# A change to a kernel

A Trainium2 kernel in raw Bass. Each change is traced through the code before it is run; then its result is given, and at the end why.

## The inputs

From the reference program:

~~~python
D_MODEL = 1024
BATCH = 1
SEQ = 256
DEPTH = 2
DEC_BATCH = 8
DEC_SEQ = 8
PAST_LEN = 256
PAGE_SIZE = 128
N_A_LAYERS = DEPTH // 2
N_B_LAYERS = DEPTH - N_A_LAYERS
A_HEADS = 8
A_DV = D_MODEL // A_HEADS
A_DK = A_DV // 2
A_HK = A_HEADS * A_DK
A_HV = A_HEADS * A_DV
A_PROJ = 2 * A_HK + 2 * A_HV + 2 * A_HEADS
MLSTM_CHUNK = 64
B_HEADS = 8
B_HD = D_MODEL // B_HEADS
B_HW = B_HEADS * B_HD
MOBA_BLOCK = 256
MOBA_TOPK = 3
PROMPT_Q_BLOCK = 16
D_FF = 2816
EPS = 1e-6
kernel_name = "yoco_mlstm_moba_macaron_step"
F32 = jnp.float32
_drawn_inputs = setup_inputs
def setup_inputs(seed: int = 0) -> dict:
    key = jax.random.key(seed)
    ks = jax.random.split(key, 24)
    n_pages = PAST_LEN // PAGE_SIZE
    n_pool = (DEC_BATCH * n_pages * 5) // 4
    nrm = jax.random.normal
    x_prompt = nrm(ks[0], (BATCH, SEQ, D_MODEL), F32)
    x_sample = nrm(ks[1], (DEC_BATCH, DEC_SEQ, D_MODEL), F32)
    state_c = 0.1 * nrm(ks[2], (N_A_LAYERS, DEC_BATCH, A_HEADS, A_DK, A_DV), F32)
    state_n = 0.1 * nrm(ks[3], (N_A_LAYERS, DEC_BATCH, A_HEADS, A_DK), F32)
    state_m = 0.5 * nrm(ks[4], (N_A_LAYERS, DEC_BATCH, A_HEADS), F32)
    cache_k = nrm(ks[5], (n_pool, PAGE_SIZE, B_HEADS, B_HD), F32)
    cache_v = nrm(ks[6], (n_pool, PAGE_SIZE, B_HEADS, B_HD), F32)
    page_table = jax.random.permutation(ks[7], n_pool)[:DEC_BATCH * n_pages].reshape(DEC_BATCH, n_pages).astype(jnp.int32)
    g_norm = 1.0 + 0.02 * nrm(ks[8], (DEPTH, 3, D_MODEL), F32)
    w_ffn_in = nrm(ks[9], (DEPTH, 2, D_MODEL, 2 * D_FF), F32) * D_MODEL ** -0.5
    w_ffn_out = nrm(ks[10], (DEPTH, 2, D_FF, D_MODEL), F32) * D_FF ** -0.5
    w_in_a = nrm(ks[11], (N_A_LAYERS, D_MODEL, A_PROJ), F32) * D_MODEL ** -0.5
    b_gate_a = jnp.concatenate([0.1 * nrm(ks[12], (N_A_LAYERS, A_HEADS), F32),
                                3.0 + 0.1 * nrm(ks[13], (N_A_LAYERS, A_HEADS), F32)], axis=-1)
    g_head_a = 1.0 + 0.02 * nrm(ks[14], (N_A_LAYERS, A_HV), F32)
    w_out_a = nrm(ks[15], (N_A_LAYERS, A_HV, D_MODEL), F32) * A_HV ** -0.5
    g_kv = 1.0 + 0.02 * nrm(ks[16], (D_MODEL,), F32)
    w_kv = nrm(ks[17], (D_MODEL, 2 * B_HW), F32) * D_MODEL ** -0.5
    w_q_b = nrm(ks[18], (N_B_LAYERS, D_MODEL, B_HW), F32) * D_MODEL ** -0.5
    w_out_b = nrm(ks[19], (N_B_LAYERS, B_HW, D_MODEL), F32) * B_HW ** -0.5
    g_final = 1.0 + 0.02 * nrm(ks[20], (D_MODEL,), F32)
    return {"x_prompt": x_prompt, "x_sample": x_sample, "state_c": state_c, "state_n": state_n,
            "state_m": state_m, "cache_k": cache_k, "cache_v": cache_v, "page_table": page_table,
            "g_norm": g_norm, "w_ffn_in": w_ffn_in, "w_ffn_out": w_ffn_out, "w_in_a": w_in_a,
            "b_gate_a": b_gate_a, "g_head_a": g_head_a, "w_out_a": w_out_a, "g_kv": g_kv,
            "w_kv": w_kv, "w_q_b": w_q_b, "w_out_b": w_out_b, "g_final": g_final}
def setup_inputs(seed=0):
    import zlib
    import numpy as np
    out = dict(_drawn_inputs(seed))
    spreads = {}
    factors = {'g_head_a': 5.491, 'g_kv': 8.074, 'g_final': 8.649}
    for name, (base, spread) in spreads.items():
        noise = np.random.default_rng([zlib.crc32(name.encode()), seed]).standard_normal(out[name].shape)
        drawn = base * np.exp(spread * noise) if base else spread * noise
        out[name] = __import__('jax').numpy.asarray(drawn.astype(out[name].dtype))
    for name, factor in factors.items():
        out[name] = (out[name] * factor).astype(out[name].dtype)
    return out
~~~

## The kernel

This version passes the check below. Parts that the changes do not touch are left out, as marked.

~~~python
from contextlib import ExitStack
import concourse.bass as bass
from concourse import mybir
D = 1024
KT = D // 128
TP, NB, TS = 256, 8, 8
NS = NB * TS
T = TP + NS
FF = 2816
FK = FF // 128
HALF = FK // 2
H = 8
DK, DV = 64, 128
HP = H // 2
PAST, PAGE = 256, 128
NPG = PAST // PAGE
# ... lines 17 to 20 left out
RAW = 4
QKV_UNITS, O_UNITS = 8, 4
# ... lines 23 to 30 stand in the diff
def slopes():
    return [2.0 ** (-8.0 * (h + 1) / H) for h in range(H)]
class Chain:
    def __init__(self, eng, sem):
        self.eng, self.sem, self.n = eng, sem, 0
# ... lines 36 to 39 left out
def trunk_program(nc, w_in, w_out, w_a, w_oa, w_kv, w_q, w_ob, w_gate, x_in, par_in, con_in, row_in,
                  c0_in, n0_in, kc_in, vc_in, pt_in,
                  y_out, k_out, v_out, cp_out, cs_out, np_out, ns_out, m_out):
# ... lines 43 to 46 left out
    with ctx:
        def sb(name, shape, dt=f32, where=ctx):
            return where.enter_context(nc.sbuf_tensor(name, shape, dt))
        def sem(name):
            return ctx.enter_context(nc.semaphore(name))
# ... lines 52 to 64 left out
        pp = work[:, 0:768].rearrange("p (s k) -> p s k", s=2)
        pt = work[:, 768:1536].rearrange("p (s k) -> p s k", s=2)
# ... lines 67 to 72 stand in the diff
        pages = sb("pages", [1, NB * NPG], i32)
        mhalf = sb("mhalf", [128, 3])
        with ExitStack() as ov:
            with ExitStack() as own:
                qT = sb("qT", [128, HP, T], f32, own)
                kT = sb("kT", [128, HP, 384], f32, own)
# ... lines 79 to 85 stand in the diff
                fa = sb("fa", [8, T], f32, own)
# ... lines 87 to 101 stand in the diff
                ac_rhs = sb("ac_rhs", [8, 2, 4, H], f32, own)
                acb = sb("acb", [128, 4, H], f32, own)
                n0 = sb("n0", [NB, H, DK], f32, own)
                nn = sb("nn", [NB, H, DK], f32, own)
# ... lines 106 to 110 left out
            with ExitStack() as own:
# ... lines 112 to 115 left out
                ss = sb("ss", [128, 4, PAST + SLOT], f32, own)
                o_rows = sb("o_rows", [128, 4, DV], f32, own)
                st = sb("st", [128, 2, 6], f32, own)
# ... lines 119 to 125 stand in the diff
        s_x = [sem(f"x_loaded{m}") for m in range(KT)]
        s_n0 = sem("state_n_loaded")
# ... lines 128 to 155 left out
        cp_out_s = sem("prompt_state_stored")
# ... lines 157 to 163 left out
        rows_a = sem("rows_by_vector_done")
        rows_b = sem("rows_by_scalar_done")
        rows_t = sem("rows_transposed")
        cols_done = sem("columns_done")
# ... lines 168 to 173 left out
        tr_done = sem("transposes_done")
        tr_free = sem("transposes_evacuated")
# ... lines 176 to 181 stand in the diff
        p_done = sem("head_products_done")
        qm_done = sem("head_queries_spread")
# ... lines 184 to 186 left out
        cp_done = sem("prompt_state_copied")
# ... lines 188 to 194 left out
        ot_tr = sem("head_transposed")
# ... lines 196 to 222 left out
        at = 0
# ... lines 224 to 258 left out
        def _(sp):
            def slot_free(r):
                before = r - RAW
                if before >= 0 and cached_at(before) is None:
                    sp.wait_ge(lo_done, unit_at(before) + 1)
                elif before >= 0:
                    sp.wait_ge(kv_used, cached_at(before) + 1)
            def load(r, src, w):
                slot_free(r)
                sp.dma_start(raw[:, r % RAW, 0:w], src).then_inc(loaded[r % RAW], 16)
            def ffn(f):
                base = raw_of(U_FFN[f])
                for k in range(RAW):
                    load(base + k, w_in[f, k], PAIR)
                    if f == 0 and k == 0:
                        for m in range(KT):
                            sp.dma_start(x[:, m, :], x_in[:, m, :]).then_inc(s_x[m], 16)
                    if f == 0 and k == 1:
                        sp.dma_start(con[:, :], con_in).then_inc(s_con, 16)
                        sp.dma_start(row[:, :], row_in).then_inc(s_con, 16)
                        sp.dma_start(wg[:, :, :], w_gate).then_inc(s_con, 16)
                        sp.dma_start(pages[:, :], pt_in).then_inc(s_pg, 16)
                with sp.Fori(0, (FK - RAW) // RAW) as i:
                    for j in range(RAW):
                        sp.wait_ge(lo_done, i * RAW + (U_FFN[f] + j + 1))
                        sp.dma_start(raw[:, (base + j) % RAW, 0:PAIR],
# ... lines 285 to 290 left out
            sp.dma_start(par[:, :], par_in).then_inc(s_par, 16)
# ... lines 292 to 303 left out
            sp.wait_ge(s_pg, 16)
            def load_cache(c):
# ... lines 306 to 308 left out
                for j in range(NPG):
                    at = NPG * (c % NB) + j
                    page = sp.value_load(pages[0:1, at:at + 1], min_val=0, max_val=kc_in.shape[0] - 1)
                    sp.dma_start(raw[:, r % RAW, j * 1024:j * 1024 + 1024],
# ... lines 313 to 319 left out
            for m in range(KT):
                sp.wait_ge(y_done, m + 1)
# ... lines 322 to 328 stand in the diff
            def passes(out, wh, wl, mh, ml, first, last):
# ... lines 330 to 332 left out
            def chunk(out, s, c):
                for kt in range(KT):
                    mm = chunk_part(out, s, c, kt)
                return mm
# ... lines 337 to 342 left out
            def pair_unit(n, p, n_at, p_at, h_wait=None, between=None, added=None):
# ... lines 344 to 352 left out
                else:
                    for kt in range(KT):
# ... lines 355 to 357 left out
                        for c in range(2):
                            mm = chunk_part(bank[b + c][:, 0:T], n_at % 2, c, kt)
                    mm.then_inc(unit_done, 1)
# ... lines 361 to 367 left out
            def total(j):
                pe.wait_ge(sum_done, KT * (j + 1))
                if j == 0:
                    pe.wait_ge(s_con, 48)
# ... lines 372 to 374 left out
            def ffn(f, h_wait, between, behind=None):
# ... lines 376 to 384 left out
                def out_chunk(m, m_at, wait_hidden):
# ... lines 386 to 388 left out
                    for part in range(2):
                        pe.wait_ge(lo_done, m * 2 + (u + FK + part + 1))
                        s = (u + FK + part) % 2
                        for kt in range(HALF):
# ... lines 393 to 395 left out
                            mm = passes(out, w_hi[:, s, kt * 128:kt * 128 + 128],
                                        w_lo[:, s, kt * 128:kt * 128 + 128],
                                        f_hi[:, g, :], f_lo[:, g, :], g == 0, g == FK - 1)
                        mm.then_inc(unit_done, 1)
# ... lines 400 to 405 left out
            def turn_values(p, v_unit):
                pe.wait_ge(pair_free, p + 1)
                for c in range(2):
# ... lines 409 to 412 left out
                    for t in range(3):
                        w = 128 if t < 2 else NS
                        mm = pe.transpose(bank[4 + g % 2][0:w, t * 128:t * 128 + 128],
                                          v_st[:, v_unit % 2, c, t * 128:t * 128 + w], ident)
                    mm.then_inc(tr_done, 1)
            ffn(0, split_at_kt(0), lambda: total(0))
            def gates():
                total(1)
                pe.wait_ge(wgg_done, KT)
                for kt in range(KT):
                    mm = pe.matmul(bank[7][0:40, 0:T], wg[:, kt, :], x[:, kt, :],
                                   start=(kt == 0), stop=(kt == KT - 1))
                mm.then_inc(gates_mm, 1)
            def turn_rows():
                pe.wait_ge(rows_a, 1)
# ... lines 428 to 434 stand in the diff
                    mm = pe.matmul(bank[7][:, 0:32], row[:, R_HALF + 128 * half:R_HALF + 128 * half + 128],
                                   ac_rhs[:, half, :, :].rearrange("k a h -> k (a h)"),
                                   start=(half == 0), stop=(half == 1))
                mm.then_inc(acb_mm, 1)
            def turn_keys(t):
                if t < 2:
                    pe.wait_ge(cols_done, 3)
                else:
                    pe.wait_ge(kw_done, t - 1)
                w = 128 if t < 2 else NS
                for hp in range(HP):
                    mm = pe.transpose(bank[6 + t % 2][0:w, hp * 128:hp * 128 + 128],
                                      kT[:, hp, t * 128:t * 128 + w], ident)
                mm.then_inc(kt_tr, 1)
# ... lines 449 to 456 left out
            def head_scores(h):
                hp, r = h // 2, slice(64 * (h % 2), 64 * (h % 2) + 64)
# ... lines 459 to 469 stand in the diff
                          start=True, stop=True).then_inc(head_s, 1)
            def head_outputs(h):
                W = DV + 1
# ... lines 473 to 477 left out
                if h == 0:
                    pe.wait_ge(kw_done, 3)
# ... lines 480 to 497 stand in the diff
                                   v_tok[0:64, 2, h, 0:DV], start=True, stop=True)
                mm.then_inc(head_o, 1)
            def head_turn(h):
# ... lines 501 to 510 stand in the diff
            turn_values(P_A + 2, 0)
# ... lines 512 to 525 left out
            for h in range(H):
# ... lines 527 to 530 left out
                else:
                    pe.wait_ge(p_done, H)
                    for t in range(2):
                        pe.matmul(bank[4][0:1, :], ones[:, 0:1], kw[:, t, :], start=(t == 0), stop=(t == 1))
                    pe.matmul(bank[5][0:8, 0:8], con[0:64, C_LAST:C_LAST + 8], cols[0:64, 2, 64:72],
# ... lines 536 to 538 left out
            def gated_at_kt(kt):
                if kt == 2:
                    head_turn(H - 1)
# ... lines 542 to 548 stand in the diff
            units(U_KV, P_KV, 0, 1, h_wait=split_at_kt(4 * KT), between=lambda: total(3))
            pe.wait_ge(x_ready, 3 * KT)
# ... lines 551 to 566 left out
            def prompt_turn(h):
# ... lines 568 to 570 left out
                for i in range(3):
                    mm = pe.transpose(bank[6][:, i * 128:i * 128 + 128],
                                      pp[:, h % 2, i * 128:i * 128 + 128], ident)
                mm.then_inc(pr_t, 1)
            def prompt_outputs(h):
# ... lines 576 to 578 left out
                pe.matmul(bank[7][:, 0:256], v_tok[:, 0, h, 0:DV], pt[:, h % 2, 0:256], start=True, stop=False)
                pe.matmul(bank[7][:, 128:256], v_tok[:, 1, h, 0:DV], pt[:, h % 2, 256:384],
                          start=False, stop=True).then_inc(pr_o, 1)
            def new_scores(r):
                for k in range(QB):
                    h, t = QB * (r // 2) + k, TP + SLOT * (r % 2)
                    pe.matmul(bank[r][SLOT * k:SLOT * k + SLOT, PAST:PAST + SLOT], qa[:, h, t:t + SLOT],
                              k_all[:, h, t:t + SLOT], start=True, stop=False, skip_group_check=True)
            def cache_scores(b):
# ... lines 588 to 591 left out
                for h in range(H):
                    k, out = h % QB, bank[2 * (h // QB) + b // 4]
                    mm = pe.matmul(out[SLOT * k:SLOT * k + SLOT, 0:PAST], q_spread[:, h, b // 4, own],
                                   keys[:, :, h, :], start=False, stop=(b % 4 == 3), skip_group_check=True)
                mm.then_inc(kv_used, 1)
            def turn_probs(i):
# ... lines 598 to 602 left out
                pe.transpose(bank[r][0:w, 256:384], ss[:, r, PAST + SLOT - w:PAST + SLOT], ident).then_inc(sm_t, 1)
            def cache_outputs(b):
# ... lines 605 to 615 left out
                for g in range(2):
                    r = 2 * g + q
                    for pg in range(NPG):
                        for k in range(QB):
                            v = pg * 1024 + (QB * g + k) * 128
                            mm = pe.matmul(outs[g][SLOT * k:SLOT * k + SLOT, :],
                                           p_spread[:, pg, r, k, own], raw[:, raw_at % RAW, v:v + 128],
                                           start=False, stop=(b % 4 == 3 and pg == 1), skip_group_check=True)
                    if g == 0 and b == NB - 1:
                        mm.then_inc(sm_og, 1)
                mm.then_inc(kv_used, 1)
            def turn_early_outputs():
                pe.wait_ge(sm_oc, 2)
                for g in range(2):
                    mm = pe.transpose(bank[4][:, g * 128:g * 128 + 128], o_rows[:, 2 * g, :], ident)
                mm.then_inc(sm_ot, 1)
            def turn_late_outputs(g):
# ... lines 633 to 638 left out
                pe.transpose(bank[5 - g][:, 0:128], o_rows[:, 2 * g + 1, :], ident).then_inc(sm_ot, 1)
# ... lines 640 to 679 left out
        def _(sc):
# ... lines 681 to 684 left out
            def split_half(n, n_at, r_val, part):
# ... lines 686 to 690 left out
                sc.activation(w_hi[:, n_at % 2, part * w:part * w + w],
                              raw[:, raw_of(n_at) % RAW, part * w:part * w + w], ACT.Copy).then_inc(hi_done, 1)
# ... lines 693 to 705 left out
            def h_split(m, norm):
                sc.activation(h_hi[:, m, :], x[:, m, :], ACT.Copy,
                              scale=par[:, P_G + KT * norm + m:P_G + KT * norm + m + 1]).then_inc(hh_done, 1)
            def root_of(j):
# ... lines 710 to 712 left out
                sc.activation(root[:, :], bank[6][:, 0:T], ACT.Sqrt, bias=epsc[:, 0:1], scale=1.0 / D
                              ).then_inc(root_done, 1)
            def hidden(f, k, k_at):
# ... lines 716 to 721 left out
                sc.activation(dst, up[:, k_at % 2, :], ACT.Copy).then_inc(hid_hi, 1)
# ... lines 723 to 743 left out
            sc.wait_ge(s_set, 4)
# ... lines 745 to 750 stand in the diff
                    g = count * 2 + c
# ... lines 752 to 754 left out
                    sc.activation(v_tok[:, 0:2, h, 0:DV], b[:, 0:256].rearrange("p (t d) -> p t d", t=2), ACT.Copy)
                    sc.activation(v_tok[0:NS, 2, h, 0:DV], b[0:NS, 256:384], ACT.Copy).then_inc(tr_free, 1)
            def tanh(c):
                sc.wait_ge(o_kept, c + 1)
                sc.activation(og[:, c, :], og[:, c, :], ACT.Tanh, scale=0.5).then_inc(tanh_done, 1)
# ... lines 760 to 764 left out
            chain.link(sc.activation(fa[:, :], fa[:, :], ACT.Exp, scale=-1.0))
            sc.activation(fa[:, :], fa[:, :], ACT.Ln, bias=1.0).then_inc(ln_done, 1)
            split_at(U_A + 3)
# ... lines 768 to 779 stand in the diff
            copy_values(1)
            split_at(U_A + 7)
            copy_values(2)
# ... lines 783 to 789 stand in the diff
            split_at(U_A + 8)
            copy_values(3)
            def decay(h):
                sc.wait_ge(d_done, h + 1)
# ... lines 794 to 802 stand in the diff
                                  accum_out=ssqh[:, t:t + 1]).then_inc(ssq_h, 1)
            def head_scale(h):
                sc.wait_ge(s_pow, h + 1)
                if h >= 1:
                    sc.wait_ge(ot_tr, h)
                for t in range(3):
                    sc.activation(ot[:, t, :], bank[6][:, t * (DV + 1):t * (DV + 1) + DV], ACT.Copy,
                                  scale=scl[:, t:t + 1]).then_inc(ot_done, 1)
            def z_split(h):
                sc.wait_ge(z_done, h + 1)
                sc.activation(h_hi[:, h, :], og[:, h, :], ACT.Copy).then_inc(hh_done, 1)
# ... lines 814 to 844 left out
            def after_oa():
# ... lines 846 to 848 left out
                split_at(U_FFN[1] + 1)
# ... lines 850 to 856 stand in the diff
            root_of(3)
# ... lines 858 to 873 left out
            def prompt_exp(h):
# ... lines 875 to 877 left out
                for c, i in ((slice(0, 128), 0), (slice(128, 384), 1)):
                    sc.activation(pp[:, h % 2, c], pp[:, h % 2, c], ACT.Exp, bias=st[:, h % 2, i:i + 1],
                                  accum_out=st[:, h % 2, 2 + i:3 + i]).then_inc(pr_e, 1)
            def prompt_copy(h):
# ... lines 882 to 884 left out
                sc.activation(pt[:, h % 2, :], bank[6][:, 0:384], ACT.Copy).then_inc(pr_tc, 1)
            def prompt_hi(h):
                sc.wait_ge(pr_o, h + 1)
                sc.activation(h_hi[:, h, 0:TP], bank[7][:, 0:TP], ACT.Copy).then_inc(pr_hi, 1)
            def sample_exp(i):
                r = ORDER[i]
                sc.wait_ge(sm_m, i + 1)
                sc.activation(ss[:, r, :], ss[:, r, :], ACT.Exp, bias=sst[:, 0, r:r + 1],
                              accum_out=sst[:, 1, r:r + 1]).then_inc(sm_e, 1)
            def sample_rows(r, out):
                sc.activation(o_rows[:, r, :], out, ACT.Copy, scale=sst[:, 2, r:r + 1]
                              ).then_inc(sm_oc, 1)
            def early_hi():
                sc.wait_ge(sm_ot, 1)
                sc.activation(h_hi[:, :, TP:TP + SLOT], bank[4][:, 0:256].rearrange("p (h x) -> p h x", h=H),
                              ACT.Copy).then_inc(sm_hi, 1)
            def late_hi(g):
                sc.wait_ge(sm_ot, g + 2)
                sc.activation(h_hi[:, 4 * g:4 * g + 4, TP + SLOT:T],
                              bank[5 - g][:, 0:128].rearrange("p (h x) -> p h x", h=QB),
                              ACT.Copy).then_inc(sm_hi, 1)
# ... lines 906 to 943 left out
        def _(ve):
# ... lines 945 to 974 left out
            def hidden(f, k, k_at):
# ... lines 976 to 985 left out
                ve.tensor_tensor(lo, up[:, k_at % 2, :], hi.bitcast(f32), ALU.subtract).then_inc(hid_lo, 1)
# ... lines 987 to 1021 left out
            def first_post():
                split_at(1)
                rms_of(0)
                ve.wait_ge(s_con, 48)
# ... lines 1026 to 1061 left out
            chain.link(ve.tensor_tensor(g40[:, :], bank[7][0:40, 0:T], rms[0:40, :], ALU.mult))
            ve.tensor_scalar(tmp[:, :], g40[0:8, :], par[0:8, P_BI:P_BI + 1], None, ALU.add)
            chain.link(ve.tensor_scalar(fz[:, :], g40[32:40, :], par[32:40, P_BF:P_BF + 1], None, ALU.add))
            ve.scalar_tensor_tensor(out=fa[:, :], in0=fz[:, :], scalar=-1.0, in1=fz[:, :],
# ... lines 1066 to 1070 left out
            chain.link(ve.scalar_tensor_tensor(out=fz[:, :], in0=fz[:, :], scalar=0.0, in1=fa[:, :],
                                               op0=ALU.min, op1=ALU.subtract))
            chain.link(ve.tensor_tensor_scan(cb[:, :], row[:, R_MUL:R_MUL + T], fz[:, :], 0.0,
                                             ALU.mult, ALU.add))
            chain.link(ve.tensor_tensor(tmp[:, :], tmp[:, :], cb[:, :], ALU.subtract))
            chain.link(ve.tensor_tensor_scan(cm[:, :], row[:, R_NEG:R_NEG + T], tmp[:, :], 0.0,
                                             ALU.add, ALU.max))
            chain.link(ve.tensor_tensor(cm[:, :], cm[:, :], row[:, R_M0:R_M0 + T], ALU.max))
            project(2)
            split_at(U_A + 4)
            ve.tensor_scalar(neg[:, 0:T], cm[:, :], -1.0, None, ALU.mult)
            ve.tensor_tensor(fa[:, :], row[:, R_M0:R_M0 + T], cm[:, :], ALU.subtract).then_inc(dm_done, 1)
            ve.tensor_tensor(mt[:, :], cb[:, :], cm[:, :], ALU.add).then_inc(mt_done, 1)
            seqs = "k (b t) -> k b t"
            ve.tensor_scalar(g40[0:8, 0:TP], tmp[:, 0:TP], cm[:, TP - 1:TP], None, ALU.subtract
                             ).then_inc(aw_done, 1)
            ve.tensor_tensor(g40[0:8, TP:T].rearrange(seqs, b=NB), tmp[:, TP:T].rearrange(seqs, b=NB),
# ... lines 1088 to 1101 stand in the diff
                                 row[:, R_DEL:R_DEL + 8].unsqueeze(1).to_broadcast([8, 4, H]), ALU.mult
                                 ).then_inc(ac_done, 1)
# ... lines 1104 to 1108 left out
            def weigh_keys(t):
                w = 128 if t < 2 else NS
                ve.wait_ge(kt_tr, t + 1)
                ve.tensor_tensor(kw[0:w, t, :].rearrange("p (h d) -> p h d", h=H),
                                 bank[6 + t % 2][0:w, :].rearrange("p (h d) -> p h d", h=H),
                                 cols[0:w, t, 32:40].unsqueeze(2).to_broadcast([w, H, DK]), ALU.mult
                                 ).then_inc(kw_done, 1)
            ve.wait_ge(cols_done, 2)
# ... lines 1117 to 1120 left out
            def decay(h):
                hp, r = h // 2, slice(64 * (h % 2), 64 * (h % 2) + 64)
                ve.wait_ge(head_s, h + 1)
                for t, (o, i) in enumerate((((0, 256), 0), ((256, 384), 128), ((384, 448), 256))):
                    ins = ve.scalar_tensor_tensor(
                        out=dmat[:, o[0]:o[1]], in0=bank[4][:, i:i + o[1] - o[0]], scalar=cols[:, t, h:h + 1],
                        in1=con[:, C_CAP + o[0]:C_CAP + o[1]], op0=ALU.add, op1=ALU.min)
# ... lines 1128 to 1135 stand in the diff
            def weights(h):
                ve.wait_ge(w_done, h + 1)
                ve.tensor_tensor(pmat[:, 0:448], bank[5][:, 0:448], dmat[:, :], ALU.mult).then_inc(p_done, 1)
            def outputs(h):
                o3 = bank[6][:, 0:3 * (DV + 1)].rearrange("p (t d) -> p t d", t=3)
                ve.wait_ge(head_o, h + 1)
                chain.link(ve.tensor_scalar(den[:, :].unsqueeze(2), o3[:, :, DV:DV + 1], -1.0, None, ALU.mult))
                ve.tensor_tensor(den[:, :].unsqueeze(2), den[:, :].unsqueeze(2),
                                 o3[:, :, DV:DV + 1], ALU.max).then_inc(den_done, 1)
                ve.wait_ge(den_done, h + 1)
                chain.link(ve.tensor_tensor(den[:, :].unsqueeze(2), den[:, :].unsqueeze(2),
                                            cols[:, :, 96 + h:97 + h], ALU.max))
# ... lines 1148 to 1152 left out
            def states(h):
                if h >= 1:
                    ve.wait_ge(cn_out, 16 * h)
                for a in range(4):
                    ins = ve.scalar_tensor_tensor(
                        out=cn[:, a, :], in0=c0[:, h % 2, a, 0:DV], scalar=acb[:, a, h:h + 1],
                        in1=bank[7][:, a * 128:a * 128 + 128], op0=ALU.mult, op1=ALU.add)
                ins.then_inc(cn_done, 1)
            def gated(h):
                ve.wait_ge(ot_tr, h + 1)
# ... lines 1163 to 1166 left out
            def z_split(h):
                ve.wait_ge(hh_done, 2 * KT + h + 1)
                ve.tensor_tensor(h_lo[:, h, :], og[:, h, :], h_hi[:, h, :].bitcast(f32), ALU.subtract
# ... lines 1170 to 1200 left out
            chain.link(ve.tensor_tensor(n0[:, :, :], n0[:, :, :],
                                        al[:, :].unsqueeze(2).to_broadcast([NB, H, DK]), ALU.mult))
# ... lines 1203 to 1211 left out
            def after_oa():
# ... lines 1213 to 1216 left out
                split_at(U_FFN[1] + 1)
# ... lines 1218 to 1224 stand in the diff
                ve.wait_ge(unit_done, U_KV + k + 1)
# ... lines 1226 to 1287 left out
            def prompt_lo(h):
                ve.wait_ge(pr_hi, h + 1)
                ve.tensor_tensor(h_lo[:, h, 0:TP], bank[7][:, 0:TP], h_hi[:, h, 0:TP].bitcast(f32),
                                 ALU.subtract).then_inc(pr_lo, 1)
# ... lines 1292 to 1313 left out
            def early_lo():
                ve.wait_ge(sm_hi, 1)
                ve.tensor_tensor(h_lo[:, :, TP:TP + SLOT], bank[4][:, 0:256].rearrange("p (h x) -> p h x", h=H),
                                 h_hi[:, :, TP:TP + SLOT].bitcast(f32), ALU.subtract).then_inc(sm_lo, 1)
            def late_lo(g):
                ve.wait_ge(sm_hi, g + 2)
                ve.tensor_tensor(h_lo[:, 4 * g:4 * g + 4, TP + SLOT:T],
                                 bank[5 - g][:, 0:128].rearrange("p (h x) -> p h x", h=QB),
                                 h_hi[:, 4 * g:4 * g + 4, TP + SLOT:T].bitcast(f32), ALU.subtract).then_inc(sm_lo, 1)
# ... lines 1323 to 1359 left out
        def _(gp):
            def add_squares(j):
                for m in range(KT):
# ... lines 1363 to 1367 left out
                        gp.tensor_copy(sqsum[:, :], sq[:, m % 2, :]).then_inc(sum_done, 1)
# ... lines 1369 to 1374 stand in the diff
            gp.memset(v_tok[:, 2, :, 0:DV], 0.0).then_inc(s_set, 1)
            gp.wait_ge(s_set, 4)
# ... lines 1377 to 1387 stand in the diff
            gp.wait_ge(mo_done, 2)
            gp.dma_start(m_out, mo[:, :]).then_inc(s_out, 16)
            def keys_of(h):
                if h >= 2:
                    gp.wait_ge(head_o, h - 1)
                gp.tensor_tensor(kwm[:, h % 2, :, :],
                                 kw[0:NS, 2, h * DK:h * DK + DK].unsqueeze(1).to_broadcast([NS, NB, DK]),
                                 con[0:NS, C_BM:C_BM + NB].unsqueeze(2).to_broadcast([NS, NB, DK]), ALU.mult
# ... lines 1396 to 1398 left out
            keys_of(1)
# ... lines 1400 to 1407 stand in the diff
                    gp.dma_start(c0[:, h % 2, :, :], c0_in[h + 2]).then_inc(c0_load[h % 2], 16)
# ... lines 1409 to 1416 left out
            gp.dma_start(v_out, v_tok[:, :, :, 0:DV]).then_inc(s_out, 16)
# ... lines 1418 to 1424 left out
def _constants():
    import numpy as np
    con = np.zeros((128, C_COLS), np.float32)
    p = np.arange(128)[:, None]
    con[:, C_ID:C_ID + 128] = np.eye(128)
    con[:, C_ONE:C_ONE + 128] = 1.0
    s, t = p, np.arange(256)[None, :]
    con[:, C_CAP:C_CAP + 256] = np.where(s <= t, 0.0, -BIG)
    con[:, C_CAP + 256:C_CAP + 384] = np.where(s <= t[:, :128], 0.0, -BIG)
    ts = np.arange(NS)[None, :]
    con[:, C_CAP + 384:C_CAP + 448] = np.where((p < NS) & (p // TS == ts // TS) & (p <= ts), 0.0, -BIG)
    masked = -1e30
    con[:, C_ND:C_ND + 128] = np.where(t[:, :128] <= p, t[:, :128] - p, masked)
    con[:, C_ND + 128:C_ND + 384] = np.where(t <= 128 + p, t - 128 - p, masked)
    con[:, C_NDS:C_NDS + 256] = t - (PAST + p % TS)
    tn, pn = t[:, :SLOT], p % SLOT
    con[:, C_NDS + 256:C_NDS + 256 + SLOT] = np.where((pn // TS == tn // TS) & (tn <= pn), tn - pn, masked)
    con[:, C_SL:C_SL + 2] = np.array(slopes()).reshape(2, QB).T[np.arange(128) // SLOT]
# ... lines 1443 to 1449 stand in the diff
    starts[0] = True
    starts[TP::TS] = True
    row[:, R_MUL:R_MUL + T] = np.where(starts, 0.0, 1.0)
    row[:, R_NEG:R_NEG + T] = np.where(starts, -BIG, 0.0)
    row[:, R_DEL:R_DEL + 8] = np.eye(8)
    return con, row
def _pair_units(w, first, second):
    import numpy as np
    a = w.reshape(KT, 128, -1)
    out = np.empty((len(first), 128, 2, KT, 128), w.dtype)
# ... lines 1460 to 1466 left out
def kernel(**inputs):
    import numpy as np
# ... lines 1469 to 1471 left out
    a = {k: np.asarray(v) for k, v in inputs.items()}
    w_ffn_in = a["w_ffn_in"].reshape(4, D, 2 * FF)
    w_ffn_out = a["w_ffn_out"].reshape(4, FF, D)
    HK, HV = H * DK, H * DV
    w_in_a = a["w_in_a"][0]
    a_first = [*range(HK, 2 * HK + HV, 256), *range(0, HK, 256), *range(2 * HK + HV, 2 * HK + 2 * HV, 256)]
    gate_w = np.zeros((128, KT, 40), np.float32)
    g = w_in_a[:, 2 * HK + 2 * HV:].reshape(KT, 128, 2 * H).transpose(1, 0, 2)
    gate_w[:, :, 0:8], gate_w[:, :, 32:40] = g[:, :, 0:8], g[:, :, 8:16]
    par = np.zeros((128, P_COLS), np.float32)
# ... lines 1482 to 1488 left out
    con, row = _constants()
    row[:, R_M0 + TP:R_M0 + T] = np.repeat(a["state_m"][0].T, TS, axis=1)
    xs = np.concatenate([a["x_prompt"].reshape(TP, D), a["x_sample"].reshape(NS, D)])
    c0 = np.empty((H, 2, DK, 4, DV + 1), np.float32)
    c0[..., 0:DV] = a["state_c"][0].reshape(4, 2, H, DK, DV).transpose(2, 1, 3, 0, 4)
    c0[..., DV] = a["state_n"][0].reshape(4, 2, H, DK).transpose(2, 1, 3, 0)
# ... lines 1495 to 1531 left out
    return tuple(np.ascontiguousarray(o) for o in out)
~~~

## The check

Each version is built for the chip and then run in the instruction-level simulator with its race detector on. The run must end, and the outputs must be finite and agree with the reference within bounds. A version can fail by a data race, a semaphore race, a deadlock, NaN or inf, wrong values, a read of memory that it has not written, or a refusal by the build. The simulator fills memory that was never written with NaN and refuses most reads of bytes that still belong to an earlier tile.

## Change 1, to the kernel above

~~~diff
--- before.py
+++ after.py
@@ -23,8 +23,8 @@
 C_ID, C_ONE, C_CAP, C_ND, C_NDS, C_BM, C_LAST, C_SL = 0, 128, 256, 704, 1088, 1376, 1384, 1392
 C_COLS = 1400
 QB, SLOT, RB = 4, 32, 160
-R_SEL, R_HALF, R_MUL, R_NEG, R_DEL, R_M0 = 0, 1024, 1280, 1600, 1920, 1928
-R_COLS = 2248
+R_HALF, R_MUL, R_NEG, R_DEL, R_M0 = 0, 256, 576, 896, 904
+R_COLS = 1224
 P_G, P_HEAD, P_BI, P_BF = 0, 64, 72, 73
 P_COLS = 74
 N_A0, N_A1, N_A2, N_KV, N_B0, N_B1, N_B2, N_FIN = range(8)
@@ -67,6 +67,7 @@
         v_tok = sb("v_tok", [128, 3, H, DV + 1])
         con = sb("con", [128, C_COLS])
         row = sb("row", [8, R_COLS])
+        sel = sb("sel", [40, H, 128], f32r)
         par = sb("par", [128, P_COLS])
         wg = sb("wg", [128, KT, 40])
         epsc = sb("epsc", [128, 1])
@@ -79,7 +80,7 @@
                 og = sb("og", [128, H, T], f32, own)
                 kw = sb("kw", [128, 3, H * DK], f32, own)
                 kwm = sb("kwm", [NS, 2, NB, DK], f32, own)
-                rows = sb("rows", [128, T], f32, own)
+                rows = sb("rows", [128, T + 2 * TS], f32, own)
                 cols = sb("cols", [128, 3, 128], f32, own)
                 g40 = sb("g40", [40, T], f32, own)
                 fz = sb("fz", [8, T], f32, own)
@@ -87,15 +88,16 @@
                 cb = sb("cb", [8, T], f32, own)
                 cm = sb("cm", [8, T], f32, own)
                 neg = sb("neg", [8, 384], f32, own)
+                neg_hl = sb("neg_hl", [40, 384], f32r, own)
                 mt = sb("mt", [8, T], f32, own)
                 tmp = sb("tmp", [8, T], f32, own)
                 mo = sb("mo", [8, 1 + NB], f32, own)
                 dmat = sb("dmat", [128, 448], f32, own)
                 pmat = sb("pmat", [128, 512], f32, own)
-                qm = sb("qm", [128, 2, 4 * (NS + 2 * TS)], f32, own)
+                qm = sb("qm", [128, 2, 4, SLOT], f32, own)
                 c0 = sb("c0", [128, 2, 4, DV + 1], f32, own)
                 cn = sb("cn", [128, 4, DV], f32, own)
-                cpn = sb("cpn", [DK, DV], f32, own)
+                cpn = sb("cpn", [2 * DK, DV], f32, own)
                 ot = sb("ot", [128, 3, DV], f32, own)
                 junk = sb("junk", [128, 3, DV], f32, own)
                 ssqh, den, var, scl = (sb(n, [128, 3], f32, own) for n in ("ssqh", "den", "var", "scl"))
@@ -119,7 +121,7 @@
                 sst = sb("sst", [128, 3, 4], f32, own)
         npp = pmat[0:1, :]
         ident, ones = con[:, C_ID:C_ID + 128], con[:, C_ONE:C_ONE + 128]
-        sel = row[:, R_SEL:R_SEL + 1024].rearrange("k (h p) -> k h p", h=H)
+        spread_ident = ident.rearrange("p (a x) -> p a x", a=4)[:, :, 0:2 * TS]
         bank = [ctx.enter_context(nc.psum_tensor(f"bank{i}", [128, 512], f32)) for i in range(8)]
         s_par = sem("parameters_loaded")
         s_con = sem("constants_loaded")
@@ -176,6 +178,10 @@
         kt_tr = sem("keys_transposed")
         kw_done = sem("weighted_keys_done")
         zero_done = sem("zeros_set")
+        sel_set = sem("selector_zeros_set")
+        sel_done = sem("selector_made")
+        neg_hi = sem("neg_hi_done")
+        neg_lo = sem("neg_lo_done")
         head_s = sem("head_scores_done")
         d_done = sem("head_decay_done")
         w_done = sem("head_weights_done")
@@ -322,7 +328,7 @@
                 sp.dma_start(y_out[:, m, :], x[:, m, :]).then_inc(s_y, 16)
             sp.wait_ge(s_y, 16 * KT)
             sp.wait_ge(cn_out, 16 * H)
-            sp.wait_ge(cp_out_s, 16 * H)
+            sp.wait_ge(cp_out_s, 16 * H // 2)
             sp.wait_ge(s_out, 16 * 5)
         @block.tensor
         def _(pe):
@@ -428,7 +434,11 @@
                 pe.wait_ge(rows_b, 4)
                 for t in range(3):
                     w = 128 if t < 2 else NS
-                    mm = pe.transpose(bank[6][0:w, t * 128:t * 128 + 128], rows[:, t * 128:t * 128 + w], ident)
+                    pe.transpose(bank[6][0:w, t * 128:t * 128 + 128], rows[:, t * 128:t * 128 + w], ident)
+                for a in range(4):
+                    at = TP + 2 * TS * a
+                    mm = pe.matmul(bank[6][SLOT * a:SLOT * a + SLOT, 384:392], rows[:, at:at + SLOT],
+                                   ident[:, 96:104], start=True, stop=True, skip_group_check=True)
                 mm.then_inc(rows_t, 1)
                 pe.wait_ge(ac_done, 2)
                 for half in range(2):
@@ -459,11 +469,14 @@
                 if h == 0:
                     pe.wait_ge(pair_free, P_A + 7)
                     pe.wait_ge(tr_free, 8)
+                    pe.wait_ge(sel_done, 2)
+                    pe.wait_ge(neg_hi, 1)
+                    pe.wait_ge(neg_lo, 1)
                 else:
                     pe.wait_ge(pair_free, P_A + 8)
                     pe.wait_ge(qm_done, 2 * h)
                     pe.wait_ge(p_done, h)
-                pe.matmul(bank[4][:, 0:384], sel[:, h, :], neg[:, :], start=True, stop=True)
+                pe.matmul(bank[4][:, 0:384], sel[:, h, :], neg_hl[:, :], start=True, stop=True)
                 pe.matmul(bank[5][:, 0:256], kT[r, hp, 0:128], qT[r, hp, 0:256], start=True, stop=True)
                 pe.matmul(bank[5][:, 256:384], kT[r, hp, 128:256], qT[r, hp, 128:256], start=True, stop=True)
                 pe.matmul(bank[5][:, 384:448], kT[r, hp, 256:384], qT[r, hp, 256:320],
@@ -480,18 +493,24 @@
                     pe.wait_ge(pair_free, P_A + 8)
                 else:
                     pe.wait_ge(ot_done, 3 * h)
-                    pe.wait_ge(cp_done, h)
+                    pe.wait_ge(cp_done, (h + 1) // 2)
                     pe.wait_ge(cn_done, h)
                 pe.matmul(o[:, 0:W], pmat[:, 0:128], v_tok[:, 0, h, :], start=True, stop=True)
                 pe.matmul(o[:, W:2 * W], pmat[:, 128:256], v_tok[:, 0, h, :], start=True, stop=False)
                 pe.matmul(o[:, W:2 * W], pmat[:, 256:384], v_tok[:, 1, h, :], start=False, stop=True)
-                pe.matmul(o[:, 2 * W:3 * W], pmat[0:64, 384:512], v_tok[0:64, 2, h, :], start=True, stop=True)
                 for a in range(4):
-                    pe.matmul(o[0:64, 2 * W:3 * W], qm[:, h % 2, a * NS:a * NS + NS], c0[:, h % 2, a, :],
-                              start=False, stop=(a == 3), skip_group_check=True)
-                for t in range(2):
-                    pe.matmul(bank[2][0:64, 0:DV], kw[:, t, h * 64:h * 64 + 64], v_tok[:, t, h, 0:DV],
-                              start=(t == 0), stop=(t == 1))
+                    pe.matmul(o[SLOT * a:SLOT * a + SLOT, 2 * W:3 * W], qm[:, h % 2, a, :], c0[:, h % 2, a, :],
+                              start=True, stop=False, skip_group_check=True)
+                for a in range(4):
+                    at = 384 + 2 * TS * a
+                    pe.matmul(o[SLOT * a:SLOT * a + SLOT, 2 * W:3 * W], pmat[:, at:at + SLOT], v_tok[:, 2, h, :],
+                              start=False, stop=True, skip_group_check=True)
+                if h % 2 == 0:
+                    for t in range(2):
+                        for g in range(2):
+                            pe.matmul(bank[2][64 * g:64 * g + 64, 0:DV], kw[:, t, (h + g) * 64:(h + g) * 64 + 64],
+                                      v_tok[:, t, h + g, 0:DV], start=(t == 0), stop=(t == 1),
+                                      skip_group_check=True)
                 for a in range(4):
                     mm = pe.matmul(bank[7][:, a * 128:a * 128 + 128],
                                    kwm[:, h % 2, 2 * a:2 * a + 2, :].rearrange("t b d -> t (b d)"),
@@ -501,10 +520,9 @@
                 pe.wait_ge(ot_done, 3 * h + 3)
                 if h >= 1:
                     pe.wait_ge(z_done, h)
-                for t in range(3):
-                    w = 128 if t < 2 else NS
-                    mm = pe.transpose(bank[3][:, t * 128:t * 128 + w], ot[0:w, t, :], ident[0:w, 0:w])
-                mm.then_inc(ot_tr, 1)
+                for t in range(2):
+                    pe.transpose(bank[3][:, t * 128:t * 128 + 128], ot[:, t, :], ident)
+                pe.matmul(bank[3][:, TP:T], ot[:, 2, :], spread_ident, start=True, stop=True).then_inc(ot_tr, 1)
             units(U_A, P_A, 0, 1, h_wait=split_at_kt(KT), between=gates)
             pe.wait_ge(x_ready, KT)
             units(U_A, P_A, 1, 4)
@@ -542,7 +560,7 @@
                     pe.matmul(bank[6][0:8, :], con[0:64, C_BM:C_BM + 8], kw[0:64, 2, :],
                               start=True, stop=True).then_inc(n_mm, 1)
                 pe.wait_ge(hl_done, 2 * KT + kt + 1)
-            pe.wait_ge(cp_done, H)
+            pe.wait_ge(cp_done, H // 2)
             units_to_x(U_OA, P_OA, KT, 0, 4, gated_at_kt)
             pe.wait_ge(n_done, 2)
             ffn(1, split_at_kt(3 * KT), None, lambda: total(2))
@@ -745,6 +763,11 @@
             def first_post():
                 split_at(1)
                 root_of(0)
+                sc.wait_ge(s_con, 48)
+                sc.wait_ge(sel_set, 1)
+                for i in range(2):
+                    sc.activation(sel[32 * i:32 * i + 8, :, :],
+                                  ident[0:8, 0:8].unsqueeze(2).to_broadcast([8, H, 128]), ACT.Copy).then_inc(sel_done, 1)
             ffn(0, 1, N_A1, first_post, 0)
             def copy_values(count):
                 for c in range(2):
@@ -768,12 +791,14 @@
             split_at(U_A + 4)
             sc.wait_ge(zero_done, 4)
             sc.wait_ge(dm_done, 1)
-            sc.activation(rows[64:72, :], fa[:, :], ACT.Exp).then_inc(rows_b, 1)
+            sc.activation(rows[64:72, 0:T], fa[:, :], ACT.Exp).then_inc(rows_b, 1)
             sc.activation(neg[:, T:384], fa[:, TP:T], ACT.Exp).then_inc(rows_b, 1)
             sc.wait_ge(mt_done, 1)
-            sc.activation(rows[96:104, :], mt[:, :], ACT.Exp, scale=-1.0).then_inc(rows_b, 1)
+            sc.activation(rows[96:104, 0:T], mt[:, :], ACT.Exp, scale=-1.0).then_inc(rows_b, 1)
             sc.wait_ge(aw_done, 2)
-            sc.activation(rows[32:40, :], g40[0:8, :], ACT.Exp).then_inc(rows_b, 1)
+            sc.activation(rows[32:40, 0:T], g40[0:8, :], ACT.Exp).then_inc(rows_b, 1)
+            sc.wait_ge(rows_b, 2)
+            sc.activation(neg_hl[0:8, :], neg[:, :], ACT.Copy).then_inc(neg_hi, 1)
             split_at(U_A + 5)
             copy_values(0)
             split_at(U_A + 6)
@@ -783,7 +808,8 @@
             sc.wait_ge(rows_t, 1)
             sc.activation(cols[:, 0:2, :], bank[6][:, 0:256].rearrange("p (t r) -> p t r", t=2), ACT.Copy
                           ).then_inc(cols_done, 1)
-            sc.activation(cols[0:NS, 2, :], bank[6][0:NS, 256:384], ACT.Copy).then_inc(cols_done, 1)
+            sc.activation(cols[0:NS, 2, :], bank[6][0:NS, 256:384], ACT.Copy)
+            sc.activation(cols[:, 2, 96:104], bank[6][:, 384:392], ACT.Copy).then_inc(cols_done, 1)
             sc.wait_ge(acb_mm, 1)
             sc.activation(acb[:, :, :], bank[7][:, 0:32].rearrange("p (a h) -> p a h", a=4), ACT.Copy
                           ).then_inc(cols_done, 1)
@@ -794,9 +820,10 @@
                 sc.activation(dmat[:, :], dmat[:, :], ACT.Exp).then_inc(w_done, 1)
             def head_squares(h):
                 sc.wait_ge(head_o, h + 1)
-                if h >= 1:
-                    sc.wait_ge(cp_out_s, 16 * h)
-                sc.activation(cpn[:, :], bank[2][0:DK, 0:DV], ACT.Copy).then_inc(cp_done, 1)
+                if h % 2 == 0:
+                    if h >= 2:
+                        sc.wait_ge(cp_out_s, 16 * (h // 2))
+                    sc.activation(cpn[:, :], bank[2][:, 0:DV], ACT.Copy).then_inc(cp_done, 1)
                 sc.wait_ge(den_done, h + 1)
                 for t in range(3):
                     sc.activation(junk[:, t, :], bank[6][:, t * (DV + 1):t * (DV + 1) + DV], ACT.Square,
@@ -850,7 +877,7 @@
                 root_of(2)
                 sc.wait_ge(s_out, 16 * 3)
                 sc.wait_ge(cn_out, 16 * H)
-                sc.wait_ge(cp_out_s, 16 * H)
+                sc.wait_ge(cp_out_s, 16 * H // 2)
             ffn(1, 3, N_KV, after_oa, 2 * KT)
             split_at(U_KV + 1)
             update(3, KT - 1, N_KV, (x_ready, 3 * KT))
@@ -1088,14 +1115,15 @@
                              cm[:, TP:T].rearrange(seqs, b=NB)[:, :, TS - 1:TS].to_broadcast([8, NB, TS]),
                              ALU.subtract).then_inc(aw_done, 1)
             ve.wait_ge(zero_done, 4)
-            ve.tensor_copy(rows[0:8, :], tmp[:, :]).then_inc(rows_a, 1)
+            ve.tensor_copy(rows[0:8, 0:T], tmp[:, :]).then_inc(rows_a, 1)
             ve.wait_ge(mt_done, 1)
             ve.tensor_copy(mo[:, 0:1], mt[:, TP - 1:TP]).then_inc(mo_done, 1)
             ve.tensor_copy(mo[:, 1:1 + NB].unsqueeze(2), mt[:, TP:T].rearrange(seqs, b=NB)[:, :, TS - 1:TS]
                            ).then_inc(mo_done, 1)
             project(3)
             split_at(U_A + 5)
-            ve.wait_ge(rows_b, 2)
+            ve.wait_ge(neg_hi, 1)
+            ve.tensor_tensor(neg_hl[32:40, :], neg[:, :], neg_hl[0:8, :].bitcast(f32), ALU.subtract).then_inc(neg_lo, 1)
             for half in range(2):
                 last = neg[:, T:384].rearrange("k (a s t) -> k a s t", a=4, s=2)[:, :, half, TS - 1:TS]
                 ve.tensor_tensor(ac_rhs[:, half, :, :], last.to_broadcast([8, 4, H]),
@@ -1128,8 +1156,7 @@
                 ins.then_inc(d_done, 1)
                 for half in range(2):
                     ve.tensor_tensor(
-                        qm[64 * half:64 * half + 64, h % 2, :].rearrange("p (a x) -> p a x", a=4)[
-                            :, :, 8 * half:8 * half + 8],
+                        qm[64 * half:64 * half + 64, h % 2, :, 8 * half:8 * half + 8],
                         qT[r, hp, TP:T].rearrange("p (a s t) -> p a s t", a=4, s=2)[:, :, half, :],
                         bank[4][r, T:384].rearrange("p (a s t) -> p a s t", a=4, s=2)[:, :, half, :],
                         ALU.mult).then_inc(qm_done, 1)
@@ -1218,7 +1245,7 @@
                 rms_of(2)
                 ve.wait_ge(s_out, 16 * 3)
                 ve.wait_ge(cn_out, 16 * H)
-                ve.wait_ge(cp_out_s, 16 * H)
+                ve.wait_ge(cp_out_s, 16 * H // 2)
             ffn(1, N_KV, 4 * KT, after_oa)
             def kv_post(k):
                 b = 2 * ((P_KV + k) % 2)
@@ -1369,6 +1396,7 @@
                     else:
                         gp.wait_ge(sum_done, c)
                         gp.tensor_tensor(sqsum[:, :], sqsum[:, :], sq[:, m % 2, :], ALU.add).then_inc(sum_done, 1)
+            gp.memset(sel[:, :, :].bitcast(f32), 0.0).then_inc(sel_set, 1)
             gp.memset(epsc[:, :], EPS).then_inc(s_set, 1)
             gp.memset(mhalf[:, :], -0.5).then_inc(s_set, 1)
             gp.memset(v_tok[:, :, :, DV:DV + 1], 1.0).then_inc(s_set, 1)
@@ -1377,11 +1405,13 @@
             add_squares(0)
             add_squares(1)
             gp.wait_ge(unit_done, U_A)
-            gp.memset(rows[:, :], 0.0).then_inc(zero_done, 1)
+            gp.memset(neg_hl[:, :].bitcast(f32), 0.0)
+            gp.memset(rows[:, T:T + 2 * TS], 1.0)
+            gp.memset(rows[:, 0:T], 0.0).then_inc(zero_done, 1)
             gp.memset(kT[:, :, T:384], 0.0).then_inc(zero_done, 1)
             gp.memset(cols[:, 2, :], 1.0).then_inc(zero_done, 1)
             gp.memset(pmat[:, 448:512], 0.0)
-            gp.memset(qm[:, :, :], 0.0).then_inc(zero_done, 1)
+            gp.memset(qm[:, :, :, :], 0.0).then_inc(zero_done, 1)
             gp.dma_start(n0[:, :, :].rearrange("b h d -> b (h d)"), n0_in).then_inc(s_n0, 16)
             for h in range(2):
                 gp.dma_start(c0[:, h, :, :], c0_in[h]).then_inc(c0_load[h], 16)
@@ -1400,8 +1430,9 @@
             for h in range(H):
                 gp.wait_ge(s_in, h + 1)
                 gp.tensor_tensor(scl[:, :], var[:, :], mhalf[:, :], ALU.pow).then_inc(s_pow, 1)
-                gp.wait_ge(cp_done, h + 1)
-                gp.dma_start(cp_out[h], cpn[:, :]).then_inc(cp_out_s, 16)
+                if h % 2 == 0:
+                    gp.wait_ge(cp_done, h // 2 + 1)
+                    gp.dma_start(cp_out[h:h + 2].rearrange("h d v -> (h d) v"), cpn[:, :]).then_inc(cp_out_s, 16)
                 gp.wait_ge(cn_done, h + 1)
                 gp.dma_start(cs_out[h], cn[:, :, :]).then_inc(cn_out, 16)
                 if h + 2 < H:
@@ -1443,7 +1474,6 @@
     con[:, C_BM:C_BM + 8] = p // TS == np.arange(8)[None, :]
     con[:, C_LAST:C_LAST + 8] = p == np.arange(8)[None, :] * TS + TS - 1
     row = np.zeros((8, R_COLS), np.float32)
-    row[:, R_SEL:R_SEL + 1024] = np.repeat(np.eye(8), 128, axis=1)
     row[:, R_HALF:R_HALF + 64] = 1.0
     row[:, R_HALF + 192:R_HALF + 256] = 1.0
     starts = np.zeros(T, bool)
~~~

### Trace

1. Hunks in order.
- `R_SEL` goes. The row offsets become 0, 256, 576, 896, 904, and `R_COLS` is 1224.
- New tile `sel` [40,8,128] f32r replaces the view of `row`.
- `rows` is widened to 336 columns. `neg_hl` [40,384] f32r is new. `qm` is [128,2,4,32] and `cpn` is [128,128]. `spread_ident` is a view of `ident`.
- New semaphores are `sel_set`, `sel_done`, `neg_hi`, `neg_lo`.
- `cp_out_s` targets become `16 * H // 2`.
- `turn_rows`: four extra matmuls into bank 6, columns 384:392.
- `head_scores`: new waits and f32r operands. `head_outputs`: bank 6 columns 258:387 are built by quadrant, and bank 2 is written for even heads only. `head_turn`: bank 3 columns 256:320 come from a matmul.
- ScalarE: makes `sel`, `neg_hl[0:8]`, the spread `cols`, and the paired `cpn`. VectorE: makes `neg_hl[32:40]` and the new `qm` addressing. GpSimd: new memsets and paired stores. Host: the selector rows go.

2. Offsets and space. Row regions are 256+320=576, 576+320=896, 896+8=904 and 904+320=1224, so they fit exactly. `sel` costs 8·128·4 = 4096 B and `row` loses 4096 B. `neg_hl` adds 1536 B, `rows` adds 64 B, and `qm` falls from 2560 to 1024 B. `cpn` keeps 512 B per partition. Net growth is 64 B. The total cannot be formed from the printed lines.

3. Does `sel` get its bytes before use? GpSimd's first memset covers all 40 partitions and raises `sel_set`. ScalarE waits for that and for `s_con` 48, the sum of three DMAs, so `ident` has landed. It then writes partitions 0:8 and 32:40 from `ident[0:8, 0:8]`, broadcast to [8,8,128]. So `sel[k,h,p]` is 1 where k = h or k = 32+h. PE waits `sel_done` 2, which is two increments. `s_con` is fed by loads after ring entry 1, which need no free slot. No cycle.

4. `neg_hl`: GpSimd zeroes it after `unit_done` U_A, ahead of the memset that raises `zero_done`. Each Q7 core works through its instructions in order and an instruction completes when all cores do, so the later completion covers it. ScalarE has waited `zero_done` 4 (rows, kT, cols, qm). `neg[:, 0:T]` precedes `dm_done` on VectorE. `neg[:, T:384]` is the second `rows_b`, and `sc.wait_ge(rows_b, 2)` covers the same-engine read. All `rows_b` increments come from ScalarE's FIFO.

5. VectorE's subtract waits `neg_hi` 1. Its SBUF inputs both start at partition 0 and its output starts at 32, which is legal. The old `rows_b` 2 wait disappears, but `neg_hi` follows it, so `ac_rhs` still reads a finished `neg`. Could VectorE's wait hang? ScalarE issues `neg_hi` after `aw_done` 2 and `mt_done` 1, both earlier on VectorE, and after its split of U_A+4, which VectorE passed earlier. No cycle.

6. Values in bank 4: K = 40, sum = hi + lo, with partitions 8:32 zero in both operands. This rebuilds `neg` to nearly f32. Both operands are f32r. The memsets go through `.bitcast(f32)` and write zeros. The Trainium skill does not say whether the builder objects to that producer, so a small build risk stays open.

7. `turn_rows`: at = 256, 272, 288, 304, with the last end at 336, the tile's width. The product gives bank6[32a+m, 384+j] = rows[96+j, at+m]. For a = 3 and m ≥ 16 it reads the columns set to 1.0. Every partition of `rows` is finite: `rows_a` 1 and `rows_b` 4 are waited, and both memsets precede `zero_done`. Each output is one whole quadrant. Its `start` clears bits only, and the earlier transposes accumulate nothing more.

8. `cols`: the first copy of slot 2 no longer increments. The next one does, and `acb` makes 3, so all targets are met. Both copies write `cols[0:64, 2, 96:104]`. Is this a race? They sit adjacent on ScalarE with no wait between, and the second must win. The queue is strict FIFO and both stream through one pipeline. The warned case is a read after a write, and here the second reads only bank 6. Write order follows issue order as far as the FIFO goes. Whether the detector accepts a same-engine write pair is not shown. PE's unsynchronised accumulation into one bank is a like pair that runs in the kernel that passes. This is the main residual.

9. Other readers of slot 2: decay uses columns 0:8, `weigh_keys` uses 32:40, and the decoded state uses 64:72, all in the old layout. Only 96:104 is spread, and it is read with all 128 partitions by `cols[:, :, 96 + h:97 + h]`. That matches the output rows 32a+x.

10. `head_outputs`, bank 6: the two prompt blocks finish first. For each a, a `start=True` matmul with M = 32 clears quadrant a only, then writes 129 columns. The later `start=False` matmul in that quadrant adds. No start falls between a quadrant's pair. This is correct.

11. The `pmat` operand: at = 384, 400, 416, 432, ending at 464 inside 512, with 448:512 zeroed. K is now 128. Are partitions 64:128 defined? Bank 5 columns 384:448 use `kT` 256:384, whose tail is zero. `dmat` there is capped at -BIG, so exp gives 0. `v_tok[:, 2]` has zeros and a ones column on all partitions. The product is 0 and finite.

12. `qm`: half 0 fills x 0:8 on partitions 0:64, and half 1 fills x 8:16 on 64:128. x 16:32 stays zero from the memset. With `c0` partitions as (sequence, dk), rows x < 16 are tokens 16a+x. Unused rows get a finite numerator and a positive denominator: `exp(-mt)`, or 1.0 for partitions 112:128.

13. `head_turn`: `spread_ident` [128,4,16] picks ot[32a+x], giving 64 columns. A 3-D moving operand against a 2-D output already appears in `keys[:, :, h, :]`. `ot[:, 2, :]` is written on all partitions, so no unwritten read occurs.

14. Paired state: at h = 0, g = 0 and g = 1 occupy quadrants 0–1 and 2–3 of bank 2, so interleaved starts do not clear each other. Head h+1's values and keys are ready because `tr_free` 8 and `kw_done` 3 cover all heads.

15. Counts: PE at h = 1, 2, 3, 7 waits `cp_done` 1, 1, 2, 4. ScalarE raises them at h = 0, 2, 4, 6. ScalarE at h = 2, 4, 6 waits `cp_out_s` 16, 32, 48. GpSimd issues stores at h = 0, 2, 4, 6 after `cp_done` 1, 2, 3, 4. Final 64 equals 16·8//2. A `cpn` overwrite follows the previous store, so two stores are never in flight. For h = 2, bank 2 is rewritten only after `cp_done` 1. No odd-head wait is stranded.

16. Weighing: the riskiest new access is the spread copy over `cols[0:64, 2, 96:104]`. Its order rests on ScalarE's FIFO, and readers are closed by the `cols_done` increment on the second copy. The f32r memset is a lesser risk. Values, counts and first writes all close, so the forecast is a pass. If it fails, a reported race at that pair is likeliest.

Verdict before the run: it passes the check (chance of passing: 74 in 100).

### Result

The version failed with a data race.

~~~text
RaceCondition: Single-core race (core 0)
WRITE(cols) without proper synchronization with prior op WRITE(cols) which is Activation instruction #193, but this WRITE is only synchronized with Activation instructions through #185.
Prior Instruction I-6346 : ACT Activation out=[dt.float32@cols_set+256:[[384, 64], [1, 128]]] in=[dt.float32@bank6_set+256:[[512, 64], [1, 128]], 0, 1, 0] func=ActivationFunctionType.Copy 
Current Instruction I-6347 : ACT Activation out=[dt.float32@cols_set+352:[[384, 128], [1, 8]]] in=[dt.float32@bank6_set+384:[[512, 128], [1, 8]], 0, 1, 0] func=ActivationFunctionType.Copy  update:S[columns_done]++1
~~~

## Trying a fix

Step 8 found this pair: instruction I-6347 writes `cols` offset 352, columns 96:104, over bytes I-6346 wrote from offset 256 for 64 partitions, while synchronised only through #185. The repair must remove the overlap or order it; ending the first copy at column 96 removes it.

~~~diff
--- before.py
+++ after.py
@@ -809,5 +809,5 @@
             sc.activation(cols[:, 0:2, :], bank[6][:, 0:256].rearrange("p (t r) -> p t r", t=2), ACT.Copy
                           ).then_inc(cols_done, 1)
-            sc.activation(cols[0:NS, 2, :], bank[6][0:NS, 256:384], ACT.Copy)
+            sc.activation(cols[0:NS, 2, 0:96], bank[6][0:NS, 256:352], ACT.Copy)
             sc.activation(cols[:, 2, 96:104], bank[6][:, 384:392], ACT.Copy).then_inc(cols_done, 1)
             sc.wait_ge(acb_mm, 1)
~~~

The first copy now ends where the spread copy starts, so no byte of `cols` is written by both, and all `cols_done` counts stay. Columns 104:128 of slot 2 keep the 1.0 from the memset; every printed reader uses 0:8, 32:40, 64:72 or 96:104. A left-out reader is unlikely. The remaining risk lies in later code that the stop hid: head products by quadrant, paired state stores and values. Chance of passing: 85 in 100.

The patched version passed the check.

The passing run confirms that the two copies now write disjoint bytes and that no other fault stops the check; the patched version was not run on a chip. The patch cures the fault and keeps the whole change. It gives up only the refresh of columns 104:128 of slot 2, which no printed line reads. That no left-out line depends on them rests on the passing run and cannot be read from the printed code. Putting the first copy inside `chain.link(...)` would likely order the pair instead, at the price of a wait.

## Why change 1 failed

The deciding rule comes from the message: a second write to the same bytes on one engine, TensorE's writes to PSUM apart, needs synchronization with the first, and queue position does not supply it. Before the change one ScalarE copy wrote slot 2 here, so there was no pair to order.

Whether a chip would be harmed is unclear. The Trainium skill, on PSUM, calls ScalarE's queue strict FIFO, and its VectorE page measures stale same-engine reads after writes.

The trace in hindsight. Step 8 found the exact pair and then let it go: "Write order follows issue order as far as the FIFO goes." Issue order was taken for completion order. Its support, "PE's unsynchronised accumulation into one bank is a like pair", does not carry over: that same PSUM page says that matmuls complete in program order and PSUM writes land in issue order, a statement about TensorE and PSUM, while this pair is ScalarE writing SBUF.

Step 16 said the readers are closed by the `cols_done` increment. That orders readers after the second copy and gives nothing between the two writes.

The printed code gave hints. The same diff splits GpSimd's memsets into disjoint `rows[:, T:T + 2 * TS]` and `rows[:, 0:T]`, and other same-engine dependences go through `chain.link` or `gp.wait_ge(sum_done, c)`.

The recounts of the 64 B growth, the `turn_rows` columns and the `cp_done` and `cp_out_s` targets hold.

To carry over. When a change adds a second write over part of a region just written by the same engine, TensorE's writes to PSUM apart, intersect the partition and column ranges. If they overlap, look for a wait or an explicit drain that covers the first write, since an increment on the second protects only later accesses that wait for it.
